# Moving the per-level key gating of the HGRN2 level loop from VectorE to GpSimd

A Trainium2 kernel in raw Bass, reviewed for correctness before it was run.

## The reference

~~~python
import math
import jax, jax.numpy as jnp
from jax import lax
import numpy as np
D_MODEL = 1024
BATCH = 1
SEQ = 128
DEPTH = 2
DEC_BATCH = 1
DEC_SEQ = 256
PAST_LEN = 128
GRID_W = 64
N_EVEN = (DEPTH + 1) // 2
N_ODD = DEPTH // 2
D_A = D_MODEL // 2
D_B = D_MODEL - D_A
A_HEADS = 4
A_DK = D_A // A_HEADS
A_DV = D_A // A_HEADS
B_HEADS = 8
B_DH = D_B // B_HEADS
NA_ROWS = 8
NA_COLS = 16
CHUNK = 32
Q_BLOCK = 128
CONV_W = 3
D_FF = ((8 * D_MODEL // 3 + 127) // 128) * 128
N_MOD = 9
AB_IN = 5 * D_A + 3 * D_B
EPS = 1e-6
LB_MAX = 1.0 - 1e-4
kernel_name = "hybrid_hgrn2_natten_shortconv_diffusion_step"
def rmsnorm(x, g):
    xf = x.astype(jnp.float32)
    y = xf * lax.rsqrt(jnp.mean(xf * xf, axis=-1, keepdims=True) + EPS)
    return (y * g.astype(jnp.float32)).astype(x.dtype)
def adaln(cond, w, b):
    return (jax.nn.silu(cond) @ w + b)[:, None, :]
def mod_chunk(mod, i):
    return mod[..., i * D_MODEL:(i + 1) * D_MODEL]
def pre_norm(x, mod, j, g):
    return rmsnorm(x, g) * (1 + mod_chunk(mod, 3 * j + 1)) + mod_chunk(mod, 3 * j)
def post_residual(x, out, mod, j, g, w):
    return x + w * mod_chunk(mod, 3 * j + 2) * rmsnorm(out, g)
def swiglu(h, w_in, w_out):
    gate, up = jnp.split(h @ w_in, 2, axis=-1)
    return (jax.nn.silu(gate) * up) @ w_out
def hgrn2_lower_bounds(a_lb):
    p = jax.nn.softmax(a_lb.astype(jnp.float32), axis=0)
    return jnp.clip(jnp.cumsum(p, axis=0) - p[0], 0.0, LB_MAX)
def hgrn2_forget(z, lb):
    f = lb + (1.0 - lb) * jax.nn.sigmoid(z)
    log_f = jnp.maximum(jnp.log1p(-lb) + jax.nn.log_sigmoid(z), jnp.log(jnp.maximum(f, 1e-30)))
    k = (1.0 - lb) * jax.nn.sigmoid(-z)
    return log_f, k
def chunk_scan(q, k, v, log_f, s0):
    Bn, L, H, _ = q.shape
    n = L // CHUNK
    def chunks(t):
        return t.reshape(Bn, n, CHUNK, H, t.shape[-1]).transpose(1, 0, 3, 2, 4)
    causal = jnp.tril(jnp.ones((CHUNK, CHUNK), dtype=bool))[:, :, None]
    def step(S, blk):
        qc, kc, vc, gc = blk
        b = jnp.cumsum(gc, axis=2)
        diff = jnp.where(causal, b[:, :, :, None, :] - b[:, :, None, :, :], -jnp.inf)
        decay = jnp.exp(diff)
        att = jnp.einsum('bhtk,bhsk,bhtsk->bhts', qc, kc, decay)
        o = jnp.einsum('bhts,bhsv->bhtv', att, vc) + jnp.einsum('bhtk,bhkv->bhtv', qc * jnp.exp(b), S)
        b_end = b[:, :, -1:, :]
        S = (jnp.exp(b_end[:, :, 0, :])[..., None] * S
             + jnp.einsum('bhsk,bhsv->bhkv', kc * jnp.exp(b_end - b), vc))
        return S, o
    S, o = lax.scan(step, s0, (chunks(q), chunks(k), chunks(v), chunks(log_f)))
    return o.transpose(1, 0, 3, 2, 4).reshape(Bn, L, H, -1), S
def hgrn2_mixer(a_q, a_ffw, a_fbw, a_i, a_g, lb, gnorm, s0):
    Bn, L, _ = a_q.shape
    def heads(t):
        return t.astype(jnp.float32).reshape(Bn, L, A_HEADS, -1)
    q, v = heads(a_q), heads(a_i)
    logf_f, k_f = hgrn2_forget(heads(a_ffw), lb[0].reshape(A_HEADS, A_DK))
    logf_b, k_b = hgrn2_forget(heads(a_fbw), lb[1].reshape(A_HEADS, A_DK))
    o_f, s_f = chunk_scan(q, k_f, v, logf_f, s0[:, 0])
    def flip(t):
        return jnp.flip(t, axis=1)
    o_b, s_b = chunk_scan(flip(q), flip(k_b), flip(v), flip(logf_b), s0[:, 1])
    o = rmsnorm(o_f + flip(o_b), gnorm).reshape(Bn, L, D_A)
    o = o * jax.nn.silu(a_g.astype(jnp.float32))
    return o.astype(a_q.dtype), jnp.stack([s_f, s_b], axis=1)
def na_heads(t):
    Bn, L, _ = t.shape
    return t.reshape(Bn, L, B_HEADS, B_DH).transpose(0, 2, 1, 3)
def context_attention(q, k, v):
    Bn, H, L, dh = q.shape
    nb = L // Q_BLOCK
    scale = 1.0 / math.sqrt(dh)
    qb = q.reshape(Bn, H, nb, Q_BLOCK, dh).transpose(2, 0, 1, 3, 4)
    def blk(qi):
        s = jnp.einsum('bhqd,bhkd->bhqk', qi, k).astype(jnp.float32) * scale
        p = jax.nn.softmax(s, axis=-1).astype(v.dtype)
        return jnp.einsum('bhqk,bhkd->bhqd', p, v)
    o = lax.map(blk, qb)
    return o.transpose(1, 2, 0, 3, 4).reshape(Bn, H, L, dh)
def neighbourhood_attention(q, k, v, ck, cv, rpb):
    Bn, H, L, dh = q.shape
    rows = L // GRID_W
    wr = min(NA_ROWS, rows)
    scale = 1.0 / math.sqrt(dh)
    r = jnp.arange(rows)
    key_rows = jnp.clip(r - wr // 2, 0, rows - wr)[:, None] + jnp.arange(wr)[None, :]
    col = jnp.arange(GRID_W)
    c0 = jnp.clip(col - NA_COLS // 2, 0, GRID_W - NA_COLS)
    col_ok = (col[None, :] >= c0[:, None]) & (col[None, :] < c0[:, None] + NA_COLS)
    qg = q.reshape(Bn, H, rows, GRID_W, dh)
    kg = k.reshape(Bn, H, rows, GRID_W, dh)[:, :, key_rows]
    vg = v.reshape(Bn, H, rows, GRID_W, dh)[:, :, key_rows]
    s_loc = jnp.einsum('bhrqd,bhrjkd->bhrqjk', qg, kg).astype(jnp.float32) * scale
    r_idx = (key_rows - r[:, None] + NA_ROWS - 1)[:, None, :, None]
    c_idx = jnp.clip(col[None, :] - col[:, None], -(NA_COLS - 1), NA_COLS - 1) + NA_COLS - 1
    bias = rpb.astype(jnp.float32)[:, r_idx, c_idx[None, :, None, :]]
    s_loc = jnp.where(col_ok[:, None, :], s_loc + bias[None], -jnp.inf)
    s_loc = s_loc.reshape(Bn, H, rows, GRID_W, wr * GRID_W)
    s_ctx = jnp.einsum('bhrqd,bhcd->bhrqc', qg, ck).astype(jnp.float32) * scale
    p = jax.nn.softmax(jnp.concatenate([s_loc, s_ctx], axis=-1), axis=-1)
    p_loc = p[..., :wr * GRID_W].reshape(Bn, H, rows, GRID_W, wr, GRID_W).astype(v.dtype)
    p_ctx = p[..., wr * GRID_W:].astype(v.dtype)
    o = (jnp.einsum('bhrqjk,bhrjkd->bhrqd', p_loc, vg)
         + jnp.einsum('bhrqc,bhcd->bhrqd', p_ctx, cv))
    return o.reshape(Bn, H, L, dh)
def split_even(p):
    idx = [D_A, 2 * D_A, 3 * D_A, 4 * D_A, 5 * D_A, 5 * D_A + D_B, 5 * D_A + 2 * D_B]
    return jnp.split(p, idx, axis=-1)
def even_mixer_context(h, w_in, w_out, lb, gnorm):
    Bn, L, _ = h.shape
    a_q, a_ff, a_fb, a_i, a_g, b_q, b_k, b_v = split_even(h @ w_in)
    s0 = jnp.zeros((Bn, 2, A_HEADS, A_DK, A_DV), jnp.float32)
    o_a, s_fin = hgrn2_mixer(a_q, a_ff, a_fb, a_i, a_g, lb, gnorm, s0)
    q, k, v = na_heads(b_q), na_heads(b_k), na_heads(b_v)
    o_b = context_attention(q, k, v).transpose(0, 2, 1, 3).reshape(Bn, L, D_B)
    out = jnp.concatenate([o_a, o_b], axis=-1) @ w_out
    return out, s_fin, k, v
def even_mixer_latent(h, w_in, w_out, lb, gnorm, rpb, s_ctx, k_ctx, v_ctx):
    Bn, L, _ = h.shape
    a_q, a_ff, a_fb, a_i, a_g, b_q, b_k, b_v = split_even(h @ w_in)
    o_a, _ = hgrn2_mixer(a_q, a_ff, a_fb, a_i, a_g, lb, gnorm, s_ctx.astype(jnp.float32))
    o_b = neighbourhood_attention(na_heads(b_q), na_heads(b_k), na_heads(b_v), k_ctx, v_ctx, rpb)
    o_b = o_b.transpose(0, 2, 1, 3).reshape(Bn, L, D_B)
    return jnp.concatenate([o_a, o_b], axis=-1) @ w_out
def conv_mixer(h, w_in, conv_w, w_out):
    L = h.shape[1]
    b_gate, c_gate, xin = jnp.split(h @ w_in, 3, axis=-1)
    u = jnp.pad(c_gate * xin, ((0, 0), (CONV_W // 2, CONV_W // 2), (0, 0)))
    y = sum(conv_w[j] * u[:, j:j + L] for j in range(CONV_W))
    return (b_gate * y) @ w_out
def setup_inputs(seed: int = 0) -> dict:
    key = jax.random.key(seed)
    ks = jax.random.split(key, 24)
    D = D_MODEL
    def nrm(k, shape, s):
        return jax.random.normal(k, shape, jnp.float32) * s
    return {
        'x_prompt': nrm(ks[0], (BATCH, SEQ, D), 1.0),
        'x_sample': nrm(ks[1], (DEC_BATCH, DEC_SEQ, D), 1.0),
        'c': nrm(ks[2], (DEC_BATCH, D), 1.0),
        'state_hgrn': nrm(ks[3], (DEC_BATCH, N_EVEN, 2, A_HEADS, A_DK, A_DV), 0.5),
        'cache_k': nrm(ks[4], (DEC_BATCH, N_EVEN, B_HEADS, PAST_LEN, B_DH), 1.0),
        'cache_v': nrm(ks[5], (DEC_BATCH, N_EVEN, B_HEADS, PAST_LEN, B_DH), 1.0),
        'c_ctx': nrm(ks[6], (D,), 1.0),
        'mod_w': nrm(ks[7], (DEPTH, D, N_MOD * D), D ** -0.5),
        'mod_b': nrm(ks[8], (DEPTH, N_MOD * D), 0.02),
        'norm_pre': 1.0 + nrm(ks[9], (DEPTH, 3, D), 0.02),
        'norm_post': 1.0 + nrm(ks[10], (DEPTH, 3, D), 0.02),
        'ffn_w_in': nrm(ks[11], (DEPTH, 2, D, 2 * D_FF), D ** -0.5),
        'ffn_w_out': nrm(ks[12], (DEPTH, 2, D_FF, D), D_FF ** -0.5),
        'ab_w_in': nrm(ks[13], (N_EVEN, D, AB_IN), D ** -0.5),
        'ab_w_out': nrm(ks[14], (N_EVEN, D_A + D_B, D), (D_A + D_B) ** -0.5),
        'a_lb': nrm(ks[15], (N_EVEN, 2, D_A), 1.0),
        'a_gnorm': 1.0 + nrm(ks[16], (N_EVEN, A_DV), 0.02),
        'b_rpb': nrm(ks[17], (N_EVEN, B_HEADS, 2 * NA_ROWS - 1, 2 * NA_COLS - 1), 0.1),
        'cv_w_in': nrm(ks[18], (N_ODD, D, 3 * D), D ** -0.5),
        'cv_conv': nrm(ks[19], (N_ODD, CONV_W, D), CONV_W ** -0.5),
        'cv_w_out': nrm(ks[20], (N_ODD, D, D), D ** -0.5),
    }
def reference(x_prompt, x_sample, c, state_hgrn, cache_k, cache_v, c_ctx, mod_w, mod_b,
              norm_pre, norm_post, ffn_w_in, ffn_w_out, ab_w_in, ab_w_out, a_lb, a_gnorm,
              b_rpb, cv_w_in, cv_conv, cv_w_out):
    lb_all = hgrn2_lower_bounds(a_lb)
    xp, xs = x_prompt, x_sample
    new_s, new_k, new_v = [], [], []
    for l in range(DEPTH):
        mod_p = adaln(c_ctx[None, :], mod_w[l], mod_b[l])
        mod_s = adaln(c, mod_w[l], mod_b[l])
        xp = post_residual(xp, swiglu(pre_norm(xp, mod_p, 0, norm_pre[l, 0]), ffn_w_in[l, 0], ffn_w_out[l, 0]),
                           mod_p, 0, norm_post[l, 0], 0.5)
        xs = post_residual(xs, swiglu(pre_norm(xs, mod_s, 0, norm_pre[l, 0]), ffn_w_in[l, 0], ffn_w_out[l, 0]),
                           mod_s, 0, norm_post[l, 0], 0.5)
        hp = pre_norm(xp, mod_p, 1, norm_pre[l, 1])
        hs = pre_norm(xs, mod_s, 1, norm_pre[l, 1])
        j = l // 2
        if l % 2 == 0:
            op, s_fin, k_ctx, v_ctx = even_mixer_context(hp, ab_w_in[j], ab_w_out[j], lb_all[j], a_gnorm[j])
            new_s.append(s_fin)
            new_k.append(k_ctx)
            new_v.append(v_ctx)
            os_ = even_mixer_latent(hs, ab_w_in[j], ab_w_out[j], lb_all[j], a_gnorm[j], b_rpb[j],
                                    state_hgrn[:, j], cache_k[:, j], cache_v[:, j])
        else:
            op = conv_mixer(hp, cv_w_in[j], cv_conv[j], cv_w_out[j])
            os_ = conv_mixer(hs, cv_w_in[j], cv_conv[j], cv_w_out[j])
        xp = post_residual(xp, op, mod_p, 1, norm_post[l, 1], 1.0)
        xs = post_residual(xs, os_, mod_s, 1, norm_post[l, 1], 1.0)
        xp = post_residual(xp, swiglu(pre_norm(xp, mod_p, 2, norm_pre[l, 2]), ffn_w_in[l, 1], ffn_w_out[l, 1]),
                           mod_p, 2, norm_post[l, 2], 0.5)
        xs = post_residual(xs, swiglu(pre_norm(xs, mod_s, 2, norm_pre[l, 2]), ffn_w_in[l, 1], ffn_w_out[l, 1]),
                           mod_s, 2, norm_post[l, 2], 0.5)
    state_hgrn_new = jnp.stack(new_s, axis=1)
    cache_k_new = jnp.stack(new_k, axis=1)
    cache_v_new = jnp.stack(new_v, axis=1)
    return (xp, xs, state_hgrn_new, cache_k_new, cache_v_new)
_drawn_inputs = setup_inputs
def setup_inputs(seed=0):
    import zlib
    import numpy as np
    out = dict(_drawn_inputs(seed))
    spreads = {}
    factors = {'norm_post': 2.95, 'a_gnorm': 4.979, 'b_rpb': 5.025}
    for name, (base, spread) in spreads.items():
        noise = np.random.default_rng([zlib.crc32(name.encode()), seed]).standard_normal(out[name].shape)
        drawn = base * np.exp(spread * noise) if base else spread * noise
        out[name] = __import__('jax').numpy.asarray(drawn.astype(out[name].dtype))
    for name, factor in factors.items():
        out[name] = (out[name] * factor).astype(out[name].dtype)
    return out
~~~

## The kernel before

This version passed the check below.

Parts that the change does not touch are left out, as marked.

~~~python
from contextlib import ExitStack
import numpy as np
import concourse.bass as bass
from concourse import mybir
P = 128
D_MODEL, SEQ, DEC_SEQ, DEPTH = 1024, 128, 256, 2
NT = SEQ + DEC_SEQ
GROUPS = ((0, SEQ), (SEQ, NT))
KD = D_MODEL // P
D_FF = 2816
KF = D_FF // P
D_A = D_MODEL // 2
HEADS_A, HEADS_B, DH = 4, 8, 64
AB_IN = 8 * D_A
GRID_W, NA_COLS, NA_ROWS, ROWS = 64, 16, 8, DEC_SEQ // 64
RPB_W, RPB_H = 2 * NA_COLS - 1, 2 * NA_ROWS - 1
TOKS = NT // P
UNITS = HEADS_A * TOKS
EPS = 1e-6
LB_MAX = 1.0 - 1e-4
LEVELS = 7
PADDED = NT + 3
RING = 6
NEG = -1e30
# ... lines 25 to 27 left out
ALU = mybir.AluOpType
ACT = mybir.ActivationFunctionType
AX = mybir.AxisListType
PAR_MOD, PAR_PRE, PAR_POST, PAR_CONV, PAR_LB, PAR_GN, PAR_COND = 0, 144, 192, 240, 264, 272, 273
PAR_ROWS = 289
SUBLAYERS = (("ffn", 0), ("even", 0), ("ffn", 1), ("ffn", 2), ("odd", 0), ("ffn", 3))
HALF = (0.5, 1.0, 0.5, 0.5, 1.0, 0.5)
BETWEEN = ("modB", "modD", "modE", "modH", "modJ")
MOD_GROUPS = {"mod0": 2, "modA": 1, "modK": 1, "modL": 1, "modB": 1, "modC": 6, "modD": 1, "modE": 1, "modG": 1,
# ... lines 37 to 40 left out
MOD_BANK = [7, 6, 7, 3, 2, 6, 3, 3, 3, 3, 3, 3, 6, 6, 7, 6, 0, 6]
IN_SLOTS = {"ffn": 22, "even": 16, "odd": 12}
OUT_SLOTS = {"ffn": 12, "even": 4, "odd": 4}
def between(s):
    return first_group(BETWEEN[s - 1])
def constants():
    s = np.arange(P)[:, None]
    t = np.arange(P)[None, :]
    masks = np.zeros((P, LEVELS, P), np.int32)
    for lv in range(LEVELS):
        b = 1 << lv
        masks[:, lv] = (s // (2 * b) == t // (2 * b)) & (s // b != t // b)
# ... lines 53 to 92 left out
def trunk(nc, x_prompt, x_sample, c, state_hgrn, cache_k, cache_v, c_ctx, mod_w, mod_b, norm_pre, norm_post,
# ... lines 94 to 98 left out
    with ctx:
        def sb(name, shape, dt=F32):
            return ctx.enter_context(nc.sbuf_tensor(name, shape, dt))
        def sem(name):
            return ctx.enter_context(nc.semaphore(name))
        X = sb("X", [P, KD, NT])
        RAW = sb("RAW", [P, RING, 8, 256])
        WH = sb("WH", [P, 4, 8, P], F32R)
        WL = sb("WL", [P, 4, 8, P], F32R)
        TT = sb("TT", [P, 4, NT])
        SQ = sb("SQ", [P, 2, NT])
        with nc.sbuf_tensor("BELOW_KPL", [P, 512], F32):
            with nc.sbuf_tensor("KPL", [P, 4, P], F32R) as KPL:
                pass
        SUMS = sb("SUMS", [P, 3 * NT])
        ACC, ROOT, RSTD = (SUMS[:, i * NT:(i + 1) * NT] for i in range(3))
        IDENT = sb("IDENT", [P, P])
        ONES = sb("ONES", [P, P])
        LMASK = sb("LMASK", [P, LEVELS, P], I32)
        WINDOW = sb("WINDOW", [P, GRID_W])
        PAR = sb("PAR", [P, NT])
        COND = sb("COND", [P, KD, 32])
        ROWS = sb("ROWS", [P, 256])
        MOD = sb("MOD", [P, 144, 2])
        CA = sb("CA", [P, 6, KD, 2])
        CC = sb("CC", [P, 6, KD, 2])
        LBT = sb("LBT", [P, 4, 8])
        SMALL = sb("SMALL", [P, 3, 4])
        STAT = sb("STAT", [P, 8, TOKS])
        W7 = sb("W7", [P, 2, 2])
        EPSC = sb("EPSC", [P, 1])
        with nc.sbuf_tensor("OUTF", [P, KD, NT], F32) as OUTF:
            pass
        HH = sb("HH", [P, KD, NT], F32R)
        HL = sb("HL", [P, KD, NT], F32R)
        MIX_WORDS = 17152
        with nc.sbuf_tensor("AH", [P, KF, NT], F32R) as AH:
            with nc.sbuf_tensor("AL", [P, KF, NT], F32R) as AL:
                pass
        with ExitStack() as over_mix:
            def under(name, *shape):
                return over_mix.enter_context(nc.sbuf_tensor(name, [P, *shape], F32R))
            BQH, BKH = under("BQH", 4, NT), under("BKH", 4, NT)
            under("BELOW_KPH", 4 * NT + 384)
            KPH = under("KPH", 4, P)
            under("BELOW_BQL", 512 + 5 * 4 * NT)
            BQL, BKL = under("BQL", 4, NT), under("BKL", 4, NT)
        MIX = sb("MIX", [P, MIX_WORDS])
# ... lines 147 to 156 left out
        BQ, BK, BV = mix(0, 4, NT), mix(W15, 4, NT), mix(2 * W15, TOKS, 512)
        BIAS = [mix(3 * W15, 6, GRID_W), mix(AT0_BIAS, 6, GRID_W)]
        CV = mix(3 * W15 + 896, HEADS_B, DH)
        KP = SUMS[:, 0:512].rearrange("p (a b) -> p a b", a=4)
        AT0 = 3 * W15 + 1408
        QF, KFW, FF, FB, KBW, V, G = (mix(AT0 + i * W15, 4, NT) for i in range(7))
        VT = mix(AT0 + 5 * W15, TOKS, 512)
        CKR = TT[:, :, :].rearrange("p a b -> p (a b)")[:, 0:512]
        QB = BK
        ATT = mix(2 * W15, UNITS, P)
        ST = mix(3 * W15 + 384, 8, P)
        OUTM = mix(AT0 + 2 * W15, KD, NT)
        KS = G.rearrange("p h n -> p (h n)").rearrange("p (u t) -> p u t", u=UNITS)
        KJ = TT[:, :, :].rearrange("p a b -> p (a b)")
        KTOK = TT[:, :, :].rearrange("p a b -> p (a b)")[:, 0:1024].rearrange("p (h j t) -> p h j t", h=2, j=4)
        KOUT = SQ[:, :, :].rearrange("p a b -> p (a b)")[:, 0:512]
        CB, CG = mix(0, KD, PADDED), mix(KD * PADDED, KD, PADDED)
        U = mix(2 * KD * PADDED, 2, PADDED)
        Y = mix((2 * KD + 2) * PADDED, PADDED)
        OUTC = mix((2 * KD + 3) * PADDED + 1, KD, NT)
        XS = mix(0, TOKS, D_MODEL)
        XSQ = mix(TOKS * D_MODEL, TOKS, D_MODEL)
        PS = TT[:, 0:1, :].rearrange("p a (t n) -> p (a t) n", t=3)
        bank = [ctx.enter_context(nc.psum_tensor(f"bank{i}", [P, 512], F32)) for i in range(8)]
# ... lines 181 to 231 left out
        cat_hi, cat_ready = sem("cat_hi"), sem("cat_ready")
        sig_done, prep, ks_done, qb_done, q_gated, k_joined = (
            sem(n) for n in ("sig_done", "prep", "ks_done", "qb_done", "q_gated", "k_joined"))
        diag_mm, diag_out = sem("diag_mm"), sem("diag_out")
        lvl_mm, lvl_out, lvl_q, lvl_k, lvl_t = (sem(n) for n in ("lvl_mm", "lvl_out", "lvl_q", "lvl_k", "lvl_t"))
        state_landed, state_stored = sem("state_landed"), sem("state_stored")
        k_turned, k_copied, st_mm, st_ready = sem("k_turned"), sem("k_copied"), sem("st_mm"), sem("st_ready")
# ... lines 239 to 262 left out
        AB_ORDER = [10, 11, 12, 13, 14, 15, 2, 3, 4, 5, 0, 1, 6, 7, 8, 9]
# ... lines 264 to 307 left out
        def pe_half(e, st, jj, xh, xl, nk, out, first, last, i=0):
            H = 2 * stages[st]["m"] + jj
# ... lines 310 to 316 left out
        def pe_four(e, st, outs, order, high_ready, ready, tail):
            H = 2 * stages[st]["m"]
# ... lines 319 to 344 left out
            yield
        def cols3(t):
            return t[:, 0:NT]
        hh = lambda kk: HH[:, kk, :]
        hl = lambda kk: HL[:, kk, :]
        def ab_bank(tau):
            return bank[tau % 4 if tau < 12 else tau % 3 if tau < 24 else 4 + tau % 4]
        def two_halves(t, other, at, blocks, b, left=0, right=None):
            a, z = t.rearrange("p h n -> p (h n)"), other.rearrange("p h n -> p (h n)")
            step = z.offset - a.offset + (b if right is None else right) - left
            return bass.AP(tensor=a.tensor, offset=a.offset + at + left, ap=[a.ap[0], [2 * b, blocks], [step, 2], [1, b]])
        def two_totals(t, other, at, blocks, b, left, right, n):
            a, z = t.rearrange("p h n -> p (h n)"), other.rearrange("p h n -> p (h n)")
            step = z.offset - a.offset + right - left
            return bass.AP(tensor=a.tensor, offset=a.offset + at + left, ap=[a.ap[0], [2 * b, blocks], [step, 2], [0, n]])
        def mirrored(t):
            rows = t[:, SEQ:NT].rearrange("p (r c) -> p r c", c=GRID_W)
            return rows[:, :, ::-1]
        def in_rows(t):
            return t[:, SEQ:NT].rearrange("p (r c) -> p r c", c=GRID_W)
        block = ctx.enter_context(nc.Block())
        @block.sync
        def _(sp):
            def load(st, jj, src, nk, i=0):
                p, _ = ring_at(st, jj)
                return sp.dma_start(RAW[:, p, 0:nk, :], src).then_inc(raw_landed[p], 16)
            def wait_ring(g):
                if g >= RING:
                    kind, count = freed[g - RING]
                    if kind == "split":
                        sp.wait_ge(half_ready, 2 * count)
                    else:
                        sp.wait_ge(mod_used, count)
            for st, n in ring_order():
                ffn_in = st.startswith("in") and SUBLAYERS[int(st[-1])][0] == "ffn"
                if not ffn_in or n < 8 or n >= 20:
                    wait_ring(place[st, n])
                    load(st, n, *src_of(st, n))
                elif n == 8:
                    f, m = SUBLAYERS[int(st[-1])][1], stages[st]["m"]
                    w = ffn_w_in[f // 2, f % 2].rearrange("(k p) n -> p k n", p=P)
                    with sp.Fori(0, 2) as i:
                        for j in range(8, 14):
                            sp.wait_ge(half_ready, i * 12 + 2 * (m + j - RING + 1))
                            col = i * 768 + ((j // 2) * 256 + (j % 2) * D_FF)
                            load(st, j, w[:, :, bass.ds(col, 256)], 8)
        @block.gpsimd
        def _(pool):
            pool.memset(ONES[:], 1.0)
            pool.memset(COND[:], 0.0)
            pool.memset(W7[:], 1.0)
            pool.memset(EPSC[:], EPS).then_inc(const_set, 1)
            def first_splits(st):
                pool.wait_ge(half_ready, 2 * stages[st]["m"])
                for n in range(2):
                    for half in split_dve(pool, st, n, 8):
                        half()
            def half_low(st):
                pool.wait_ge(half_ready, 2 * stages[st]["m"] + 3)
                split_dve(pool, st, 1, 8)[1]()
            first_splits("in0")
            pool.dma_start(LMASK[:], level_masks).then_inc(masks_landed, 16)
            pool.dma_start(WINDOW[:], window_mask).then_inc(masks_landed, 16)
            half_low("in1")
            pool.wait_ge(masks_landed, 16 * 2)
            pool.wait_ge(h_ready, 16)
            pool.dma_start(CKR, cache_k[0, 0].rearrange("h t d -> t h d")).then_inc(ctx_landed, 16)
            pool.dma_start(CV, cache_v[0, 0].rearrange("h t d -> t h d")).then_inc(ctx_landed, 16)
            def bias_load(h):
                for j in range(2):
                    off = h * RPB_H * RPB_W + (5 - j) * RPB_W + NA_COLS - 1 - (GRID_W - 1)
                    pool.dma_start(BIAS[h % 2][64 * j:64 * j + 64], bass.AP(
                        tensor=b_rpb.tensor, offset=b_rpb.offset + off,
                        ap=[[1, GRID_W], [RPB_W, 6], [1, GRID_W]])).then_inc(bias_landed[h % 2], 16)
            bias_load(0)
            bias_load(1)
            for h in range(HEADS_B):
                pool.wait_ge(bias_landed[h % 2], 32 * (h // 2 + 1))
                pool.tensor_tensor(BIAS[h % 2], BIAS[h % 2], WINDOW[:].rearrange("p (a b) -> p a b", a=1)
                                   .broadcast_to([P, 6, GRID_W]), ALU.add).then_inc(bias_ready, 1)
                if 1 <= h < HEADS_B - 1:
                    pool.wait_ge(s_biased, 2 * h)
                    bias_load(h + 1)
            pool.wait_ge(pv_done, 24)
            pool.dma_start(ST, state_hgrn[0, 0].rearrange("w h k v -> k (w h) v")).then_inc(state_landed, 16)
            pool.wait_ge(lvl_q, 3 * LEVELS)
            first_splits("out1")
            for s in range(2, 6):
                half_low(f"in{s}")
        @block.scalar
        def _(act):
            act.dma_start(IDENT[:], identity).then_inc(setup_landed, 16)
            rows = [(PAR_MOD, mod_b.rearrange("l (t p) -> (l t) p", p=P)),
                    (PAR_PRE, norm_pre.rearrange("l j (t p) -> (l j t) p", p=P)),
                    (PAR_POST, norm_post.rearrange("l j (t p) -> (l j t) p", p=P)),
                    (PAR_CONV, cv_conv.rearrange("o w (t p) -> (o w t) p", p=P)),
                    (PAR_LB, a_lb.rearrange("o w (t p) -> (o w t) p", p=P)),
                    (PAR_GN, a_gnorm),
                    (PAR_COND, c_ctx.rearrange("(t p) -> t p", p=P)),
                    (PAR_COND + 8, c[0].rearrange("(t p) -> t p", p=P))]
            n_par = 0
            for r0, src in rows:
                done, n = 0, src.shape[0]
                while done < n:
                    tile, at = divmod(r0 + done, P)
                    k = min(n - done, P - at)
                    act.dma_start(PS[at:at + k, tile, :], src[done:done + k, :]).then_inc(setup_landed, 16)
                    done += k
                    n_par += 1
            assert n_par == 10, n_par
            xr = [x_prompt[0], x_sample[0, 0:P], x_sample[0, P:2 * P]]
            for t in range(TOKS):
                act.dma_start(XS[:, t, :], xr[t]).then_inc(x_landed, 16)
            act.wait_ge(par_ready, 1)
            act.wait_ge(const_set, 1)
            act.activation(COND[:, :, 0:2], PAR[:, PAR_COND:PAR_COND + 16].rearrange("p (g k) -> p k g", g=2),
                           ACT.Silu).then_inc(cond_ready, 1)
            act.wait_ge(lb_step, 1)
            act.activation(LBT[:, 0, :], LBT[:, 1, :], ACT.Exp).then_inc(lb_step, 1)
            def mod_rows_out(g):
                B = bank[MOD_BANK[g]]
                act.wait_ge(mod_used, 4 * g + 4)
                if g >= 1:
                    act.wait_ge(mod_turned, g)
                act.activation(ROWS[:], B[:, 0:256], ACT.Copy).then_inc(mod_rows, 1)
            def mod_cols_out(g):
                B = bank[MOD_BANK[g]]
                act.wait_ge(mod_turned, g + 1)
                act.activation(MOD[:, 8 * g:8 * g + 8, :].rearrange("p t g -> p (t g)"), B[:, 0:16],
                               ACT.Copy).then_inc(mod_cols, 1)
            def root(src, at, when):
                act.wait_ge(*when)
                act.activation(STAT[:, at, :], src, ACT.Sqrt, bias=EPSC[:, 0:1],
                               scale=1.0 / D_MODEL).then_inc(root_done, 1)
            def high_parts(s, first_full):
                act.wait_ge(coef_ready, 3 * s + 2)
                for d in range(KD):
                    act.wait_ge(h_scaled, 8 * s + d + 1)
                    for g, (t0, t1) in enumerate(GROUPS):
                        a = act.activation(HH[:, d, t0:t1], TT[:, d % 2, t0:t1], ACT.Identity,
                                           bias=MOD[:, 24 * s + d, g:g + 1], scale=CA[:, s, d, g:g + 1])
                    a.then_inc(h_hi, 1)
                    if d >= first_full:
                        act.wait_ge(h_ready, 8 * s + d - 1)
                        for g, (t0, t1) in enumerate(GROUPS):
                            a = act.activation(TT[:, 2 + d % 2, t0:t1], TT[:, d % 2, t0:t1], ACT.Identity,
                                               bias=MOD[:, 24 * s + d, g:g + 1], scale=CA[:, s, d, g:g + 1])
                        a.then_inc(h_full, 1)
                if SUBLAYERS[s][0] == "ffn":
                    act.activation(STAT[:, 7, 0:1], EPSC[:], ACT.Silu)
            def tile_squares(s, st, n, b, d):
                act.wait_ge(half_used, used(st, n, b))
                B = bank[4 + d % 4]
                o2, y2 = (ACC[:], RSTD[:]) if d == 0 else (SQ[:, d % 2, :], TT[:, 2 + d % 2, :])
                if d >= 3:
                    act.wait_ge(sq_added, 6 * s + d - 2)
                act.activation(o2, cols3(B), ACT.Square).then_inc(out_sq, 1)
                if d == 0:
                    act.wait_ge(coef_ready, 3 * s + 3)
                if s == 5 or d == 7:
                    return
                if d >= 3:
                    act.wait_ge(y_added, 6 * s + d - 2)
                for g, (t0, t1) in enumerate(GROUPS):
                    a = act.activation(y2[:, t0:t1], B[:, t0:t1], ACT.Square, scale=CC[:, s, d, g:g + 1])
                a.then_inc(out_sqy, 1)
            def tile_scaled(s, OUT, d):
                for g, (t0, t1) in enumerate(GROUPS):
                    a = act.activation(OUT[:, d, t0:t1], bank[4 + d % 4][:, t0:t1], ACT.Copy,
                                       scale=CC[:, s, d, g:g + 1])
                a.then_inc(out_done, 1)
# ... lines 516 to 568 left out
            def even(s):
                def proj(tau):
# ... lines 571 to 586 left out
                    B = ab_bank(tau)
# ... lines 588 to 599 left out
                    if part == 6:
# ... lines 601 to 603 left out
                        return
                    act.activation({0: QF, 1: FF, 2: FB}[part][:, q, :], cols3(B), ACT.Copy).then_inc(proj_out, 1)
                def gate_sigmoids(w):
                    z, k = (FF, FB)[w], (KFW, KBW)[w]
                    act.wait_ge(proj_out, 16 + 4 * w)
                    act.activation(k, z, ACT.Sigmoid, scale=-1.0).then_inc(sig_done, 1)
# ... lines 610 to 661 left out
                def join(lv):
                    b = 1 << lv
                    for j in range(3):
                        if lv:
                            act.wait_ge(lvl_k, 3 * (lv - 1) + j + 1)
                        act.activation(KJ[:, 512 * j:512 * j + 512].rearrange("p (m w i) -> p m w i", w=2, i=b),
                                       two_halves(KFW, KBW, 512 * j, 256 // b, b), ACT.Copy).then_inc(k_joined, 1)
                act.wait_ge(prep, 18)
                for lv in range(LEVELS):
                    join(lv)
                    proj(24 + lv)
# ... lines 673 to 687 left out
                for h in range(HEADS_A):
                    act.wait_ge(st_ready, 4 * h + 4)
                    if h == 0:
                        act.wait_ge(st_ready, 4 * HEADS_A)
                        for w in range(2):
                            act.dma_start(state_new[0, 0, w].rearrange("h k v -> k h v"),
                                          (KFW, KBW)[w][:, :, 0:P]).then_inc(state_stored, 16)
                    act.wait_ge(o_mm, h + 1)
                    if h >= 2:
                        act.wait_ge(o_stat, h - 1)
                    act.activation(SQ[:, h % 2, :], cols3(bank[h]), ACT.Square).then_inc(o_sq, 1)
                    act.activation(FF[:, h, :], cols3(bank[h]), ACT.Copy).then_inc(o_copied, 1)
                    if h == 1:
                        head_root(0)
                for h in range(1, HEADS_A + 1):
                    if h < HEADS_A:
                        head_root(h)
                    if h >= 1:
                        act.wait_ge(o_step, 3 * h)
                        act.activation(HH[:, h - 1, :], FF[:, h - 1, :], ACT.Copy).then_inc(cat_hi, 1)
                act.wait_ge(state_stored, 32)
                for n in range(3):
# ... lines 710 to 769 left out
        def _(dve):
# ... lines 771 to 935 left out
            def even(s):
# ... lines 937 to 943 left out
                def proj_low(tau):
                    part, q = divmod(AB_ORDER[tau // 2] * 2 + tau % 2, 4)
                    B = bank[tau % 4]
# ... lines 947 to 974 left out
                    if tau == 3:
                        coefficients(between(s))
                    if tau == 7:
                        dve.wait_ge(ctx_ready, 1)
                        dve.tensor_tensor(BKL[:, :, DEC_SEQ:NT], bank[6][:].rearrange("p (a b) -> p a b", a=4),
                                          BKH[:, :, DEC_SEQ:NT].bitcast(F32), ALU.subtract).then_inc(ctx_lo, 1)
                for step in range(24 + 1):
                    u = step
                    if u < 24:
                        top = SMALL[:, 0, u % 4:u % 4 + 1]
                        dve.wait_ge(s_mm, u + 1)
                        h, i = divmod(u, 3)
                        if i:
                            S, x0 = bank[4 + u % 2][:, 0:DEC_SEQ], (2 - 2 * (i - 1)) * GRID_W
                            dve.wait_ge(bias_ready, h + 1)
                            dve.scalar_tensor_tensor(S, BIAS[h % 2].rearrange("p a b -> p (a b)")
                                                     [:, x0:x0 + DEC_SEQ], DH ** 0.5, S, ALU.mult,
                                                     ALU.add).then_inc(s_biased, 1)
                            dve.wait_ge(s_biased, 2 * h + i)
                        dve.tensor_reduce(top, bank[4 + u % 2][:, 0:P if u % 3 == 0 else NT], AX.X,
                                          ALU.max, negate=True).then_inc(s_max, 1)
                        dve.wait_ge(s_max, 2 * u + 1)
                        dve.tensor_scalar(top, top, DH ** -0.5, None, ALU.mult).then_inc(s_max, 1)
                    u = step - 1
                    if 0 <= u < 24:
                        n = P if u % 3 == 0 else NT
                        dve.wait_ge(s_exp, u + 1)
                        dve.reciprocal(SMALL[:, 2, u % 4:u % 4 + 1], SMALL[:, 1, u % 4:u % 4 + 1]).then_inc(p_inv, 1)
                        dve.wait_ge(p_inv, u + 1)
                        dve.tensor_scalar(TT[:, u % 4, 0:n], TT[:, u % 4, 0:n], SMALL[:, 2, u % 4:u % 4 + 1], None,
                                          ALU.mult).then_inc(p_ready, 1)
                    if step < 24 and step % 2 == 0:
                        proj(12 + step // 2)
                    if step in (9, 17):
                        w = step // 8 - 1
                        dve.wait_ge(sig_done, 2 * w + 2)
                        gate((FF, FB)[w], w)
                    if step in (10, 18):
                        gate((KFW, KBW)[step // 8 - 1], step // 8 - 1, k=True)
                    if step in (11, 19):
                        clamp((FF, FB)[step // 8 - 1])
                    if step % 4 == 2 and 6 <= step < 26:
                        coefficients(g0 + step // 4 - 1)
                assert ticks[0] == 18, ticks
                dve.wait_ge(prep, 18)
                dve.wait_ge(s_mm, 24)
                flat = lambda t, j: t.rearrange("p h n -> p (h n)")[:, 512 * j:512 * j + 512]
                for j in range(3):
                    dve.tensor_tensor(flat(G, j), flat(KFW, j), flat(KBW, j), ALU.add).then_inc(ks_done, 1)
                dve.wait_ge(proj_out, 24)
                for j in range(3):
                    dve.tensor_tensor(flat(QB, j), flat(QF, j), flat(FB, j), ALU.mult).then_inc(qb_done, 1)
                dve.wait_ge(pv_done, 24)
                dve.wait_ge(v_stored, 16)
                for j in range(3):
                    dve.wait_ge(diag_mm, j + 1)
                    dve.tensor_copy(ATT[:, 4 * j:4 * j + 4, :].rearrange("p u t -> p (u t)"),
                                    bank[j][:]).then_inc(diag_out, 1)
                    dve.wait_ge(qb_done, j + 1)
                    dve.tensor_tensor(flat(QF, j), flat(QF, j), flat(FF, j), ALU.mult).then_inc(q_gated, 1)
                coefficients(g0 + 5)
                def cat_lo(ht):
                    dve.wait_ge(cat_hi, ht + 1)
                    dve.tensor_tensor(HL[:, 4 + ht, :], BQ[:, ht, :], HH[:, 4 + ht, :].bitcast(F32),
                                      ALU.subtract).then_inc(cat_ready, 1)
                def totals(lv, j):
                    b = 1 << lv
                    dve.wait_ge(lvl_k, 3 * lv + j + 1)
                    dve.wait_ge(lvl_q, 3 * lv + j + 1)
                    left, right = (two_totals(FF, FB, 512 * j, 256 // b, b, at, at, 1) for at in (0, b))
                    dve.tensor_tensor(left, left, right, ALU.mult).then_inc(lvl_t, 1)
                for lv in range(LEVELS):
                    b = 1 << lv
                    for j in range(3):
                        dve.wait_ge(lvl_mm, 3 * lv + j + 1)
                        if lv == 0:
                            dve.wait_ge(diag_out, j + 1)
                        else:
                            dve.wait_ge(lvl_out, 3 * (lv - 1) + j + 1)
                            dve.wait_ge(lvl_t, 3 * (lv - 1) + j + 1)
                        mask = LMASK[:, lv:lv + 1, :].broadcast_to([P, 4, P])
                        dve.copy_predicated(ATT[:, 4 * j:4 * j + 4, :], mask,
                                            bank[j][:].rearrange("p (u t) -> p u t", u=4)).then_inc(lvl_out, 1)
                        if lv == 0:
                            dve.wait_ge(q_gated, j + 1)
                        k = two_halves(KFW, KBW, 512 * j, 256 // b, b)
                        dve.tensor_tensor(k, k, two_totals(FF, FB, 512 * j, 256 // b, b, b, 0, b),
                                          ALU.mult).then_inc(lvl_k, 1)
                        q = two_halves(QB, QF, 512 * j, 256 // b, b)
                        dve.tensor_tensor(q, q, two_totals(FB, FF, 512 * j, 256 // b, b, b, 0, b),
                                          ALU.mult).then_inc(lvl_q, 1)
                        if j:
                            totals(lv, j - 1)
                    if 1 <= lv <= 4:
                        split_dve(dve, f"in{s}", 14 + (lv - 1) // 2, 8)[(lv - 1) % 2]()
                    totals(lv, 2)
                for ht in range(4):
                    cat_lo(ht)
                dve.wait_ge(state_landed, 16)
                dve.wait_ge(lvl_t, 3 * LEVELS)
                for h in range(HEADS_A):
                    dve.wait_ge(st_mm, h + 1)
                    B = bank[3 + h % 2]
                    for w in range(2):
                        k, f = (KFW, KBW)[w], (FF, FB)[w]
                        unit = 1 + w
                        dve.tensor_copy(k[:, h, 0:P], B[:, 256 * w:256 * w + P]).then_inc(st_ready, 1)
                        dve.scalar_tensor_tensor(k[:, h, P:2 * P], ST[:, 4 * w + h, :], f[:, h, unit * P:unit * P + 1],
                                                 B[:, 256 * w + P:256 * w + 256], ALU.mult, ALU.add) \
                            .then_inc(st_ready, 1)
                def head_lo(h):
                    dve.wait_ge(cat_hi, 4 + h + 1)
                    dve.tensor_tensor(HL[:, h, :], FF[:, h, :], HH[:, h, :].bitcast(F32),
                                      ALU.subtract).then_inc(cat_ready, 1)
                dve.wait_ge(proj_out, 32)
                for h in range(HEADS_A):
                    dve.wait_ge(o_root, h + 1)
                    dve.reciprocal(RSTD[:], ROOT[:]).then_inc(o_step, 1)
                    if h:
                        head_lo(h - 1)
                    dve.wait_ge(o_step, 3 * h + 1)
                    dve.tensor_tensor(FF[:, h, :], FF[:, h, :], RSTD[:], ALU.mult).then_inc(o_step, 1)
                    dve.wait_ge(o_step, 3 * h + 2)
                    dve.scalar_tensor_tensor(FF[:, h, :], FF[:, h, :], PAR[:, PAR_GN:PAR_GN + 1], G[:, h, :],
                                             ALU.mult, ALU.mult).then_inc(o_step, 1)
                head_lo(HEADS_A - 1)
                dve.wait_ge(half_ready, 2 * stages[f"out{s}"]["m"] + 4)
                for n_ in range(3):
                    for b in range(2):
                        ahead(dve, split_dve, s, "out", n_)[b]()
                        add_terms(s, 2 * n_ + b, OUTM)
                turnover(s, OUTM, 3)
            def odd(s):
                for t in (CB, CG, U):
                    for at in (0, SEQ + 1, PADDED - 1):
                        x = dve.memset(t[:, :, at:at + 1], 0.0)
                x.then_inc(pads_set, 1)
                dve.wait_ge(pads_set, 1)
                def conv_lo(d):
                    dve.wait_ge(cat_hi, 8 + d + 1)
                    dve.wait_ge(conv_done, d + 1)
                    for g, (t0, t1) in enumerate(GROUPS):
                        x = dve.tensor_tensor(HL[:, d, t0:t1], CG[:, d, t0 + 1 + g:t1 + 1 + g],
                                              HH[:, d, t0:t1].bitcast(F32), ALU.subtract)
                    x.then_inc(cat_ready, 1)
                for tau in range(24):
                    if tau % 2 == 0:
                        for half in ahead(dve, split_dve, s, "in", tau // 2):
                            half()
                    if tau == 3:
                        coefficients(between(s))
                    if tau < 16:
                        continue
                    d = tau - 16
                    if d == 6:
                        conv_lo(0)
                        conv_lo(1)
                    if d == 7:
                        conv_lo(2)
                        conv_lo(3)
                        conv_lo(4)
                    dve.wait_ge(half_used, used(f"in{s}", tau // 2, tau % 2))
                    dve.wait_ge(proj_out, 32 + 8 + d + 1)
                    for g, (t0, t1) in enumerate(GROUPS):
                        x = dve.tensor_tensor(U[:, d % 2, t0 + 1 + g:t1 + 1 + g], bank[tau % 4][:, t0:t1],
                                              CG[:, d, t0 + 1 + g:t1 + 1 + g], ALU.mult)
                    x.then_inc(conv_step, 1)
                    dve.wait_ge(conv_step, 4 * d + 1)
                    if d:
                        dve.wait_ge(conv_done, d)
                    n = PADDED - 2
                    taps = [PAR[:, PAR_CONV + 8 * w + d:PAR_CONV + 8 * w + d + 1] for w in range(3)]
                    y = Y[:, 0:n]
# ... lines 1148 to 1187 left out
        def _(pe):
# ... lines 1189 to 1213 left out
            def mod_turn(g):
                pick = IDENT[:].rearrange("p (q r) -> p q r", r=32)[:, :, 0:2]
                B = bank[MOD_BANK[g]]
# ... lines 1217 to 1331 left out
            def even(s):
                def proj(tau):
# ... lines 1334 to 1348 left out
                    H = 2 * (stages[f"in{s}"]["m"] + j)
# ... lines 1350 to 1380 left out
                for step in range(24 + 3):
                    u = step
                    if u < 24:
                        h, i = divmod(u, 3)
                        ht, pb = h // 2, DH * (h % 2)
                        S = bank[4 + u % 2]
# ... lines 1387 to 1443 left out
                proj(24)
                for lv in range(LEVELS):
                    b = 1 << lv
                    for j in range(3):
# ... lines 1448 to 1450 left out
                        else:
                            pe.wait_ge(lvl_out, 3 * (lv - 1) + j + 1)
                            pe.wait_ge(lvl_q, 3 * (lv - 1) + j + 1)
                        pe.wait_ge(k_joined, 3 * lv + j + 1)
                        for u in range(4 * j, 4 * j + 4):
                            mm = pe.matmul(bank[j][:, (u % 4) * P:(u % 4 + 1) * P],
                                           KJ[:, P * u:P * u + P],
                                           two_halves(QB, QF, P * u, 64 // b, b), start=True, stop=True)
                        mm.then_inc(lvl_mm, 1)
                    proj(25 + lv)
                pe.wait_ge(proj_out, 32)
                pe.wait_ge(lvl_q, 3 * LEVELS)
                for h in range(HEADS_A + 1):
                    if h < HEADS_A:
                        if h >= 1:
                            pe.wait_ge(k_copied, h)
                        for j, (k, blk) in enumerate(((KFW, 0), (KFW, 1), (KBW, 0), (KBW, 2))):
                            mm = pe.transpose(bank[5][:, j * P:(j + 1) * P], k[:, h, blk * P:(blk + 1) * P], IDENT[:])
                        mm.then_inc(k_turned, 1)
# ... lines 1470 to 1482 left out
                for h in range(HEADS_A):
                    pe.wait_ge(st_ready, 4 * h + 4)
                    O = bank[h]
                    for t in range(TOKS):
                        out = O[:, t * P:(t + 1) * P]
                        terms = [(VT[:, t, h * P:(h + 1) * P], ATT[:, TOKS * h + t, :])]
                        if t > 0:
                            first = (ST[:, h, :], KFW[:, h, P:2 * P])
                            last = (ST[:, 4 + h, :], KBW[:, h, P:2 * P])
                            terms.append((first[t - 1], QF[:, h, t * P:(t + 1) * P]))
                            terms.append((last[2 - t], QB[:, h, t * P:(t + 1) * P]))
# ... lines 1494 to 1554 left out
_INS = ['x_prompt', 'x_sample', 'c', 'state_hgrn', 'cache_k', 'cache_v', 'c_ctx', 'mod_w', 'mod_b', 'norm_pre',
        'norm_post', 'ffn_w_in', 'ffn_w_out', 'ab_w_in', 'ab_w_out', 'a_lb', 'a_gnorm', 'b_rpb', 'cv_w_in',
        'cv_conv', 'cv_w_out']
_OUTS = [(1, 128, 1024), (1, 256, 1024), (1, 1, 2, 4, 128, 128), (1, 1, 8, 128, 64), (1, 1, 8, 128, 64)]
def kernel(**inputs):
# ... lines 1560 to 1565 left out
    for name, a in given.items():
        arrays[f"in_{name}"] = a
        args.append(nc.dram_tensor(f"in_{name}", a.shape, mybir.dt.from_np(a.dtype), kind="ExternalInput").ap())
    for i, shape in enumerate(_OUTS):
        args.append(nc.dram_tensor(f"out_{i}", shape, F32, kind="ExternalOutput").ap())
# ... lines 1571 to 1574 left out
~~~

## The change

In the even mixer's level loop, VectorE multiplies both the key halves and the query halves by the running decay totals at each of seven levels. The change gives the key multiplies to GpSimd, which is otherwise waiting at that point, so that VectorE keeps the masked copy, the query multiply and the totals. GpSimd starts each key block once ScalarE has joined that block's keys into `KJ`, and from level 1 on once VectorE has updated the previous level's totals. It signals `lvl_k` as before.

~~~diff
--- before.py
+++ after.py
@@ -426,8 +426,17 @@
                     pool.wait_ge(s_biased, 2 * h)
                     bias_load(h + 1)
             pool.wait_ge(pv_done, 24)
             pool.dma_start(ST, state_hgrn[0, 0].rearrange("w h k v -> k (w h) v")).then_inc(state_landed, 16)
+            for lv in range(LEVELS):
+                b = 1 << lv
+                for j in range(3):
+                    pool.wait_ge(k_joined, 3 * lv + j + 1)
+                    if lv:
+                        pool.wait_ge(lvl_t, 3 * (lv - 1) + j + 1)
+                    k = two_halves(KFW, KBW, 512 * j, 256 // b, b)
+                    pool.tensor_tensor(k, k, two_totals(FF, FB, 512 * j, 256 // b, b, b, 0, b),
+                                       ALU.mult).then_inc(lvl_k, 1)
             pool.wait_ge(lvl_q, 3 * LEVELS)
             first_splits("out1")
             for s in range(2, 6):
                 half_low(f"in{s}")
@@ -1056,11 +1065,8 @@
                         dve.copy_predicated(ATT[:, 4 * j:4 * j + 4, :], mask,
                                             bank[j][:].rearrange("p (u t) -> p u t", u=4)).then_inc(lvl_out, 1)
                         if lv == 0:
                             dve.wait_ge(q_gated, j + 1)
-                        k = two_halves(KFW, KBW, 512 * j, 256 // b, b)
-                        dve.tensor_tensor(k, k, two_totals(FF, FB, 512 * j, 256 // b, b, b, 0, b),
-                                          ALU.mult).then_inc(lvl_k, 1)
                         q = two_halves(QB, QF, 512 * j, 256 // b, b)
                         dve.tensor_tensor(q, q, two_totals(FB, FF, 512 * j, 256 // b, b, b, 0, b),
                                           ALU.mult).then_inc(lvl_q, 1)
                         if j:
~~~

## The check

The check is the build for the chip, then a run in the instruction-level simulator with its race detector on. The run must end, and the outputs must be finite and agree with the reference within bounds. The ways it can end:

A. it passes
B. a data race: two accesses to the same memory (SBUF, PSUM or DRAM) that nothing orders, a PSUM bank conflict among them
C. a semaphore race: a wait that different increments can meet, or an increment or clear that is not ordered with a wait and can change what the wait sees
D. deadlock or hang: instructions wait on each other for ever, whether the build finds the cycle, the simulator stops, or the run times out
E. NaN or inf turns up in an output or on the way
F. wrong values: finite, but they differ from the reference by more than the check allows
G. a read of memory that was never written or still holds another tile's data, or an access out of bounds
H. the build refuses the kernel: no space, an operand or instruction that the hardware rules do not allow, or a check of the builder such as low-precision accumulation
I. the chip stops the program with an error

## The review, before the run

The arithmetic is unchanged. What changes is what `lvl_k` and `lvl_q` prove. Both used to be raised by one in-order VectorE stream that had already waited on `lvl_mm`.

**Counts and deadlock: safe.**
- `lvl_k` gets 7 × 3 = 21 increments, all from GpSimd. The largest waits are 18 in `join` and 21 in `totals`.
- GpSimd (lv, j) needs `k_joined` 3lv+j+1 and `lvl_t` 3(lv-1)+j+1. `join(lv)` needs `lvl_k` of level lv-1. `totals(lv, j)` needs `lvl_k` and `lvl_q` of its own level. The chain moves forward in lv, with no cycle.

**FF and FB: safe.**
- At level 0, `k_joined` follows `act.wait_ge(prep, 18)`, so the gates are final.
- `totals` writes FF/FB only after `dve.wait_ge(lvl_k, 3 * lv + j + 1)`, so GpSimd's read is over. The next level's read waits on `lvl_t`.

**KFW/KBW, join against GpSimd: safe.** GpSimd waits on `k_joined` for that block, and the next join waits on `lvl_k`. GpSimd's own read of what it wrote one level earlier is ordered through the same loop.

**Legality: safe.** All operands are fp32 in SBUF, with the access patterns VectorE already used. No PSUM operand is involved.

**KJ, ScalarE write against TensorE read: not ordered.**
- TensorE reads `KJ[:, P * u:P * u + P]` at level lv and then raises `lvl_mm`. ScalarE's `join(lv+1)` overwrites the same 512-word block after only `act.wait_ge(lvl_k, 3 * (lv - 1) + j + 1)`.
- Before, VectorE raised `lvl_k` after `dve.wait_ge(lvl_mm, 3 * lv + j + 1)`, so `lvl_k` also meant the matmuls had finished with `KJ`. GpSimd never waits on `lvl_mm`.
- With numbers: GpSimd (0,0) needs only `pv_done` 24 and `k_joined` 1, then raises `lvl_k` to 1. ScalarE runs `join(0)`, `proj(24)`, `join(1)`. TensorE runs `proj(24)`, then the level-0 matmuls.
- ScalarE's `proj(24)` can at most depend on TensorE's `proj(24)`, which precedes the level-0 matmuls. `join(1)` block 0 can therefore overwrite `KJ[:, 0:512]` while TensorE still reads level 0.
- At later levels `lvl_t(lv-1)` proves only `lvl_mm(lv-1)`, one level short of what the next join needs.

**KFW/KBW, GpSimd write against TensorE read after the loop: not ordered.**
- TensorE transposes `k[:, h, ...]` after `pe.wait_ge(lvl_q, 3 * LEVELS)`. It used to be enough, because VectorE did k before q.
- Now `lvl_q` = 21 is raised after `totals(6, 0)`, which proves only `lvl_k` ≥ 19. GpSimd's level-6 blocks 1 and 2 (words 512 to 1535) may still be in flight when heads 1 to 3 are transposed. No wait on `lvl_k` 21 precedes those transposes in the shown TensorE code.

**KS, VectorE read against GpSimd write: doubtful.**
- VectorE's `flat(KFW, j), flat(KBW, j)` add raises `ks_done`. GpSimd's level-0 multiply rewrites those words and does not wait on `ks_done`.
- `pv_done` 24 rests on `p_ready` 24, which VectorE raises before these adds. `join(0)` needs only `prep` 18. Nothing visible orders the two, although omitted lines could.

**Least trusted place:** the reuse of `KJ` by `join(lv)`, guarded by a `lvl_k` that no longer implies `lvl_mm`. The overlap is also likely in time: level 0 has twelve matmuls, while GpSimd can finish level 0 early because it no longer follows TensorE. The values could come out wrong too, but the race detector should stop the run first. The other two holes are of the same kind.

Chances: A 4%, B 88%, C 2%, D 1%, E 0.5%, F 3%, G 0.5%, H 1%, I 0%.

Forecast: B

## The result

The version failed with a data race.

~~~text
RaceCondition: Single-core race (core 0)
WRITE(MIX) without proper synchronization with prior op READ(MIX) which is DVE instruction #419, but this WRITE is only synchronized with DVE instructions through #418.
Prior Instruction I-4129 : DVE TensorTensor wait:S[s_mm]>=24 out=[dt.float32@MIX_set+15232:[[17152, 128], [1, 512]]] in=[dt.float32@MIX_set+7552:[[17152, 128], [1, 512]], dt.float32@MIX_set+12160:[[17152, 128], [1, 512]]] op=AluOpType.add  update:S[ks_done]++1
Current Instruction I-739 :  PL TensorTensor wait:S[k_joined]>=1 out=[dt.float32@MIX_set+7552:[[17152, 128], [2, 256], [4609, 2]]] in=[dt.float32@MIX_set+7552:[[17152, 128], [2, 256], [4609, 2]], dt.float32@MIX_set+9089:[[17152, 128], [2, 256], [1535, 2]]] op=AluOpType.mult  update:S[lvl_k]++1
~~~

## The repair

A later version passed the same check. Against the failing version:

~~~diff
--- before.py
+++ after.py
@@ -427,18 +427,21 @@
                     bias_load(h + 1)
             pool.wait_ge(pv_done, 24)
             pool.dma_start(ST, state_hgrn[0, 0].rearrange("w h k v -> k (w h) v")).then_inc(state_landed, 16)
             for lv in range(LEVELS):
                 b = 1 << lv
                 for j in range(3):
                     pool.wait_ge(k_joined, 3 * lv + j + 1)
                     if lv:
                         pool.wait_ge(lvl_t, 3 * (lv - 1) + j + 1)
+                    else:
+                        pool.wait_ge(ks_done, j + 1)
+                        pool.wait_ge(q_gated, j + 1)
                     k = two_halves(KFW, KBW, 512 * j, 256 // b, b)
                     pool.tensor_tensor(k, k, two_totals(FF, FB, 512 * j, 256 // b, b, b, 0, b),
                                        ALU.mult).then_inc(lvl_k, 1)
             pool.wait_ge(lvl_q, 3 * LEVELS)
             first_splits("out1")
             for s in range(2, 6):
                 half_low(f"in{s}")
         @block.scalar
         def _(act):
@@ -666,18 +669,19 @@
                         mod_rows_out(g0 + step // 4 - 1)
                     if step < 24 and step % 2 == 0:
                         proj(12 + step // 2)
                     if step in (7, 15):
                         gate_sigmoids(step // 8)
                 def join(lv):
                     b = 1 << lv
                     for j in range(3):
                         if lv:
+                            act.wait_ge(lvl_mm, 3 * (lv - 1) + j + 1)
                             act.wait_ge(lvl_k, 3 * (lv - 1) + j + 1)
                         act.activation(KJ[:, 512 * j:512 * j + 512].rearrange("p (m w i) -> p m w i", w=2, i=b),
                                        two_halves(KFW, KBW, 512 * j, 256 // b, b), ACT.Copy).then_inc(k_joined, 1)
                 act.wait_ge(prep, 18)
                 for lv in range(LEVELS):
                     join(lv)
                     proj(24 + lv)
                 proj(31)
                 for ht in range(4):
@@ -1459,18 +1463,19 @@
                             pe.wait_ge(lvl_q, 3 * (lv - 1) + j + 1)
                         pe.wait_ge(k_joined, 3 * lv + j + 1)
                         for u in range(4 * j, 4 * j + 4):
                             mm = pe.matmul(bank[j][:, (u % 4) * P:(u % 4 + 1) * P],
                                            KJ[:, P * u:P * u + P],
                                            two_halves(QB, QF, P * u, 64 // b, b), start=True, stop=True)
                         mm.then_inc(lvl_mm, 1)
                     proj(25 + lv)
                 pe.wait_ge(proj_out, 32)
+                pe.wait_ge(lvl_k, 3 * LEVELS)
                 pe.wait_ge(lvl_q, 3 * LEVELS)
                 for h in range(HEADS_A + 1):
                     if h < HEADS_A:
                         if h >= 1:
                             pe.wait_ge(k_copied, h)
                         for j, (k, blk) in enumerate(((KFW, 0), (KFW, 1), (KBW, 0), (KBW, 2))):
                             mm = pe.transpose(bank[5][:, j * P:(j + 1) * P], k[:, h, blk * P:(blk + 1) * P], IDENT[:])
                         mm.then_inc(k_turned, 1)
                     g = h - 1
~~~

## Which parts matter

Each of these was run through the same check:

- only the part of the repair at lines 436 to 436 (from `k = two_halves(KFW, KBW, 512 * j, 256 // b, b)`) of the failing version: failed with a data race ("RaceCondition: Single-core race (core 0) / READ(TT) without proper synchronization with prior op WRITE(TT) which is Activation instruction #374, but this READ is only synchronized with Activation instructions through #371. / Prior Instruction I-1598 : ACT Activation wait:S[lvl_k]>=1 out=[dt.float32@TT_set:[[1536, 128], [1, 512]]] in=[dt.float32@MIX_set+7552:[[17152, 128], [4, 128], [4610, 2], [1, 2]], 0, 1, 0] func=ActivationFunctionType.Copy  update:S[k_joined]++1")
- only the part of the repair at lines 675 to 675 (from `act.wait_ge(lvl_k, 3 * (lv - 1) + j + 1)`) of the failing version: failed with a data race, as before
- only the part of the repair at lines 1468 to 1468 (from `pe.wait_ge(lvl_q, 3 * LEVELS)`) of the failing version: failed with a data race, as before
- the repair without its part at lines 436 to 436 (from `k = two_halves(KFW, KBW, 512 * j, 256 // b, b)`) of the failing version: failed with a data race, as before
- the repair without its part at lines 675 to 675 (from `act.wait_ge(lvl_k, 3 * (lv - 1) + j + 1)`) of the failing version: failed with a data race ("RaceCondition: Single-core race (core 0) / READ(TT) without proper synchronization with prior op WRITE(TT) which is Activation instruction #374, but this READ is only synchronized with Activation instructions through #371. / Prior Instruction I-1598 : ACT Activation wait:S[lvl_k]>=1 out=[dt.float32@TT_set:[[1536, 128], [1, 512]]] in=[dt.float32@MIX_set+7552:[[17152, 128], [4, 128], [4610, 2], [1, 2]], 0, 1, 0] func=ActivationFunctionType.Copy  update:S[k_joined]++1")
- the repair without its part at lines 1468 to 1468 (from `pe.wait_ge(lvl_q, 3 * LEVELS)`) of the failing version: failed with a data race ("RaceCondition: Single-core race (core 0) / READ(MIX) without proper synchronization with prior op WRITE(MIX) which is Pool instruction #63, but this READ is only synchronized with Pool instructions through #62. / Prior Instruction I-800 :  PL TensorTensor wait:S[lvl_t]>=17 out=[dt.float32@MIX_set+8064:[[17152, 128], [128, 4], [4672, 2], [1, 64]]] in=[dt.float32@MIX_set+8064:[[17152, 128], [128, 4], [4672, 2], [1, 64]], dt.float32@MIX_set+9664:[[17152, 128], [128, 4], [1472, 2], [0, 64]]] op=AluOpType.mult  update:S[lvl_k]++1")

## Why

**The fault.** The change moved the key multiply from VectorE to GpSimd. It did not move the three orderings that VectorE's waits and program order had given.

**What the tool caught.** With W15 = 1536, AT0 is 6016, so KFW starts at word 7552, FF at 9088, KBW at 12160 and G at 15232.

- The prior instruction reads +7552 and +12160 and writes +15232. It is the j = 0 add, `dve.tensor_tensor(flat(G, j), flat(KFW, j), flat(KBW, j), ALU.add).then_inc(ks_done, 1)`.
- The current instruction waits `k_joined` ≥ 1 and writes +7552 with a step of 4609 = 4608 + 1 into KBW. It is GpSimd's level-0, block-0 multiply.

GpSimd's last two waits before it are `pool.wait_ge(pv_done, 24)` and `k_joined` 1. The level-0 join behind `k_joined` has no wait of its own; the wait in front of it is `act.wait_ge(prep, 18)`. VectorE issues the adds after its own `dve.wait_ge(prep, 18)`. So GpSimd is ordered through VectorE #418 but not #419, the add. If the multiply came first, G, which KS aliases, would be built from keys already multiplied. Before the change, VectorE ran add and multiply in order.

**The two races behind it.**

- With only the part at 436 added, the check stops on TT. The writer waits `lvl_k` ≥ 1 and copies with b = 2, so it is `join(1)`, block 0, writing KJ. The tool reports a later READ of TT not ordered with it. The reader is not printed; the KJ reads in the code shown are the level matmuls. `lvl_k` used to be raised after `dve.wait_ge(lvl_mm, 3 * lv + j + 1)`; GpSimd waits on no `lvl_mm`.
- With the part at 1468 left out, the writer waits `lvl_t` ≥ 17 = 3·5 + 1 + 1, so it is level 6, block 1, at 7552 + 512. The reader is synchronized only through the Pool instruction before it. That fits `lvl_q` 21, which proves `lvl_k` only to 19. The reader is not printed; the transposes after `pe.wait_ge(lvl_q, 3 * LEVELS)` read those words.

**The repair.** Each of the three parts is needed. Leaving out any one fails, and each one alone fails.

- `pool.wait_ge(ks_done, j + 1)` holds each level-0 block until the add has read the same 512 words of KFW and KBW.
- `act.wait_ge(lvl_mm, 3 * (lv - 1) + j + 1)` holds the next join until the block's matmuls are done with KJ.
- `pe.wait_ge(lvl_k, 3 * LEVELS)` holds the transposes until all 21 multiplies are done.

These are real orderings between producer and consumer, so they cure the faults.

**What is not settled.** `pool.wait_ge(q_gated, j + 1)` came in the same part as the `ks_done` wait, and the two were not run apart. VectorE raises `q_gated` after all three adds, so either wait alone seems able to order this pair (not run). In the code shown, `q_gated` guards a multiply that writes QF and reads FF; GpSimd's multiply also only reads FF and does not touch QF, so no hazard of its own is visible. Whether the outputs would have been wrong is not shown.

## On a chip

Yes, it can do harm: the Trainium skill's "Trainium Architecture — The Big Picture" says the engines run in parallel and unsynchronized access to the same memory is a real hazard. By the code, a multiply that beats the add would corrupt the key sums in G, which KS aliases, and an early `join` would hand TensorE the next level's keys. No run on a chip is shown, so how often the timing would go wrong is unknown.

## The review in hindsight

The forecast of B was right, and all three holes that the runs confirm are in the review. The deciding step was the opening one: asking what `lvl_k` and `lvl_q` still prove once VectorE no longer raises both in order. The arithmetic "proves only `lvl_k` ≥ 19" fits the race reported with the part at 1468 left out, at level 6, block 1. The `KJ` argument fits the race reported with only the part at 436 added.

The ranking did not match the order of detection. The review called `KJ` the least trusted place and the add into G merely "doubtful", yet the add is where the detector stopped first. The review had already written the path out: `p_ready` precedes the adds and `join(0)` needs only `prep` 18. Its reservation that omitted lines might order the pair was fair, since TensorE's lines before the level loop are left out.

## What to carry to other kernels

When work moves from one engine to another, list what every semaphore it raises used to imply through the old engine's program order, and look for a wait that restates each implication. Do it in at least three directions: reads the old engine made before the moved write, consumers whose completion the old engine had waited for, and later waits on a sibling semaphore that was raised after the moved one. The detector stops at the first race, so one report does not mean one fault: here three separate orderings were missing, and adding any one part of the repair alone left the kernel failing.
